# A change to a kernel

A Trainium2 kernel in Tile. Each change is traced through the code before it is run; then its result is given, and at the end why.

## The inputs

From the reference program:

~~~python
D_MODEL = 1024
BATCH = 1
SEQ = 2048
DEPTH = 1
D_MIX = 2 * D_MODEL
D_MLSTM = D_MIX // 2
NH_MLSTM = 8
DH_MLSTM = D_MLSTM // NH_MLSTM
MLSTM_CHUNK = 128
D_LRU = D_MIX - D_MLSTM
NB_LRU = 8
BS_LRU = D_LRU // NB_LRU
LRU_C = 8.0
CONV_W = 4
N_EXPERTS = 32
N_GROUPS = 8
EXPERTS_PER_GROUP = N_EXPERTS // N_GROUPS
TOP_K = 2
D_FF = D_MODEL // 2
MOE_BLOCK = 128
DEEPNORM_ALPHA = (2 * DEPTH) ** 0.25
DEEPNORM_BETA = (8 * DEPTH) ** -0.25
LN_EPS = 1e-5
N_IN = 4 * D_MLSTM + 2 * NH_MLSTM + 2 * D_LRU
IN_SPLITS = (2 * D_MLSTM, 3 * D_MLSTM, 4 * D_MLSTM, 4 * D_MLSTM + NH_MLSTM,
             4 * D_MLSTM + 2 * NH_MLSTM, 4 * D_MLSTM + 2 * NH_MLSTM + D_LRU)
kernel_name = "hymba_mlstm_rglru_deepnorm_grouped_moe"
~~~

The reference program's inputs, by name, type and shape:

~~~text
x: float32 [1, 2048, 1024]
c: float32 [1, 1024]
w_ada: float32 [1, 1024, 6144]
b_ada: float32 [1, 6144]
w_in: float32 [1, 1024, 6160]
b_in: float32 [1, 6160]
w_conv_m: float32 [1, 4, 2048]
b_conv_m: float32 [1, 2048]
mh_norm_g: float32 [1, 1024]
w_conv_r: float32 [1, 4, 1024]
b_conv_r: float32 [1, 1024]
w_a: float32 [1, 8, 128, 128]
b_a: float32 [1, 1024]
w_x: float32 [1, 8, 128, 128]
b_x: float32 [1, 1024]
lru_lambda: float32 [1, 1024]
lru_norm_g: float32 [1, 1024]
w_out: float32 [1, 2048, 1024]
w_router: float32 [1024, 32]
b_router: float32 [32]
w_gate: float32 [1, 32, 1024, 512]
w_up: float32 [1, 32, 1024, 512]
w_down: float32 [1, 32, 512, 1024]
ln_g: float32 [1, 2, 1024]
ln_b: float32 [1, 2, 1024]
~~~

## The kernel

This version passes the check below. Parts that the changes do not touch are left out, as marked.

~~~python
import math
import concourse.bass as bass
import concourse.tile as tile
from concourse import mybir
from concourse.masks import make_identity
F32 = mybir.dt.float32
F32R = mybir.dt.float32r
I32 = mybir.dt.int32
AF = mybir.ActivationFunctionType
ALU = mybir.AluOpType
PSUM = bass.MemoryType.PSUM
DRAM = bass.MemoryType.DRAM
P = 128
D = 1024
S = 2048
KD = D // P
NT = S // P
CH = 512
NCHUNK = S // CH
JC = CH // P
NH = 8
EPS = 1e-5
ALPHA = 2.0 ** 0.25
NE = 32
DFF = 512
BIG = 1e30
LROW = S // P * NE
GC0 = math.sqrt(2.0 / math.pi)
GC1 = GC0 * 0.044715
SQRT_DH = math.sqrt(128.0)
def bc(ap, shape):
    return ap.to_broadcast(shape)
class Slots:
    def __init__(self):
        self.n = 0
        self.pieces = {}
    def at(self, d, f):
        self.pieces.setdefault(self.n + d, []).append(f)
    def end(self):
        n = self.n
        self.n += 1
        for f in self.pieces.pop(n, []):
            f()
    def drain(self):
        while self.pieces:
            self.end()
def mixer_phase(tc, A, cn, y_dram, rows_dram, dec_dram, mods_dram):
    nc = tc.nc
    ident = cn["ident"]
    mask = cn["mask"]
    tri = cn["tri"]
    ones = cn["ones"]
    expm = cn["mhalf"]
    tiny = cn["tiny"]
    w_in = A["w_in"][0]
    import contextlib
    es = contextlib.ExitStack()
    with es:
        kp = es.enter_context(tc.tile_pool(name="kp", bufs=1, reuse_waits="tile"))
        sp = es.enter_context(tc.tile_pool(name="sp", bufs=4, reuse_waits="tile"))
        xp = es.enter_context(tc.tile_pool(name="xp", bufs=4, reuse_waits="tile"))
        ps = es.enter_context(tc.tile_pool(name="ps", bufs=1, space=PSUM, reuse_waits="tile"))
        start = tc.tile_pool(name="start", bufs=1, reuse_waits="tile")
        stp = start.__enter__()
        def mm(*a, **k):
            tc.keep_in_program_order(nc.tensor.matmul(*a, **k))
        def tpose(o, i, idn=ident):
            tc.keep_in_program_order(nc.tensor.transpose(o, i, idn))
        def X(shape=(P, D)):
            return xp.tile(list(shape), F32, tag="x", name="x")
        def T(tag, bufs=1, shape=(P, CH), dt=F32):
            return tp.tile(list(shape), dt, tag=tag, name=tag, bufs=bufs)
        def pacc():
            return ps.tile([P, CH], F32, tag="acc", name="acc", bufs=3)
        def ptr():
            return ps.tile([P, CH], F32, tag="tr", name="tr", bufs=2)
        stA = stp.tile([P, P], F32, name="stA")
# ... lines 78 to 83 left out
        def load_x(c):
            zt[c] = []
            for j in range(JC):
                x = X()
                r0 = c * CH + j * P
                nc.sync.dma_start(x, A["x"][0, r0:r0 + P, :])
                zt[c].append(x)
        def norm_x(c):
            for x in zt[c]:
                st = sp.tile([P, 2, 6], F32, tag="st", name="st")
                for i in range(2):
                    nc.vector.bn_stats(st[:, i, :], x[:, i * 512:(i + 1) * 512])
                mv = sp.tile([P, 2], F32, tag="mv", name="mv")
                nc.vector.bn_aggr(mv, st.rearrange("p a b -> p (a b)"))
                rs = sp.tile([P, 1], F32, tag="rs", name="rs")
                nc.vector.tensor_scalar(rs, mv[:, 1:2], EPS, None, ALU.add)
                nc.gpsimd.tensor_tensor(rs, rs, expm[:, 0:1], ALU.pow)
                nc.vector.tensor_scalar(x, x, mv[:, 0:1], rs, ALU.subtract, ALU.mult)
        load_x(0)
        wa_t = []
        for k in range(KD):
            wa = stp.tile([P, 2 * D], F32, tag="wa", name="wa", bufs=4)
            nc.sync.dma_start(wa, A["w_ada"][0, k * P:(k + 1) * P, 0:2 * D])
            wa_t.append(wa)
        stB = stp.tile([P, P], F32, name="stB")
# ... lines 109 to 114 left out
        colA = kp.tile([P, P], F32, name="colA")
        colB = kp.tile([P, P], F32, name="colB")
# ... lines 117 to 121 left out
        cc = kp.tile([P, KD], F32, name="cc")
        ch_ = sp.tile([P, KD], F32, tag="s8", name="ch_")
# ... lines 124 to 126 left out
        acc1 = stp.tile([P, 2 * D], F32, name="acc1")
        pm = kp.tile([P, 16], F32, name="pm")
# ... lines 129 to 142 left out
        sh1 = kp.tile([P, KD], F32, name="sh1")
        sc1 = kp.tile([P, KD], F32, name="sc1")
        nc.vector.tensor_add(sh1, pm[:, 0:8], colA[:, 104:112])
        nc.vector.scalar_tensor_tensor(sc1, pm[:, 8:16], 1.0, colA[:, 112:120], ALU.add, ALU.add)
        cwm = kp.tile([P, 64], F32, name="cwm")
        nc.vector.tensor_scalar(cwm, colA[:, 0:64], 0.5, None, ALU.mult)
        cbm = kp.tile([P, 16], F32, name="cbm")
        nc.vector.tensor_scalar(cbm, colB[:, 48:64], 0.5, None, ALU.mult)
        hbo = kp.tile([P, 8], F32, name="hbo")
# ... lines 152 to 154 left out
        hbg = kp.tile([P, 16], F32, name="hbg")
        nc.vector.tensor_scalar(hbg, colB[:, 72:88], 0.5, None, ALU.mult)
        def log1p_exp_neg_abs(x, z, p, w):
            nc.scalar.activation(z, x, AF.Abs)
            nc.scalar.activation(z, z, AF.Exp, scale=-1.0)
            nc.vector.tensor_scalar(p, z, 2.0, None, ALU.add)
            nc.vector.reciprocal(p, p)
            nc.vector.tensor_mul(z, z, p)
            nc.vector.tensor_mul(w, z, z)
            nc.vector.tensor_scalar(p, w, 1.0 / 17.0, None, ALU.mult)
            for q in (15, 13, 11, 9, 7, 5, 3):
                nc.vector.scalar_tensor_tensor(p, p, 1.0 / q, w, ALU.add, ALU.mult)
            nc.vector.scalar_tensor_tensor(z, p, 1.0, z, ALU.add, ALU.mult)
            nc.vector.tensor_scalar(z, z, 2.0, None, ALU.mult)
        lam = colA[:, 120:128]
        spz = kp.tile([P, 8], F32, name="spz")
        lp1 = sp.tile([P, 8], F32, tag="s8", name="lp1")
        lp2 = sp.tile([P, 8], F32, tag="s8", name="lp2")
# ... lines 173 to 175 left out
        sp2 = kp.tile([P, 8], F32, name="sp2")
        sp4 = kp.tile([P, 8], F32, name="sp4")
        nc.vector.tensor_scalar(sp2, spz, 2.0, None, ALU.mult)
        nc.vector.tensor_scalar(sp4, spz, -4.0, None, ALU.mult)
        cst = kp.tile([P, NH, 130], F32, name="cst")
        c4 = [None]
        hst = kp.tile([P, 8], F32, name="hst")
        halo = kp.tile([P, 24, 3], F32, name="halo")
# ... lines 184 to 186 left out
        for i in range(2):
            v_ = kp.tile([P, JC, 130], F32, name=f"vaug{i}")
            nc.gpsimd.memset(v_[:, :, 128:130], 1.0)
            vaug.append(v_)
        decb = kp.tile([P, 2, NH, JC], F32, name="decb")
        colsC = [kp.tile([P, JC, 24], F32, name=f"colsC{i}") for i in range(2)]
        gcar = kp.tile([NH, 1], F32, name="gcar")
        nc.gpsimd.memset(gcar, 0.0)
        bif = kp.tile([40, 1], F32, name="bif")
        nc.gpsimd.memset(bif, 0.0)
        stk = kp.tile([40, CH], F32, name="stk")
        nc.gpsimd.memset(stk, 0.0)
        wif = stp.tile([P, KD * 40], F32, name="wif").rearrange("p (k n) -> p k n", n=40)
        nc.gpsimd.memset(wif, 0.0)
        nc.sync.dma_start(wif[:, :, 0:8], w_in[:, 4096:4104].rearrange("(k p) n -> p k n", p=P))
        nc.sync.dma_start(wif[:, :, 32:40], w_in[:, 4104:4112].rearrange("(k p) n -> p k n", p=P))
        nc.sync.dma_start(bif[0:8], A["b_in"][0, 4096:4104].rearrange("(h o) -> h o", o=1))
        nc.sync.dma_start(bif[32:40], A["b_in"][0, 4104:4112].rearrange("(h o) -> h o", o=1))
        ifh = kp.tile([P, KD, 40], F32R, name="ifh")
        ifl = kp.tile([P, KD, 40], F32R, name="ifl")
        nc.scalar.activation(ifh, wif, AF.Copy)
        nc.vector.tensor_sub(ifl, wif, ifh.bitcast(F32))
        start.__exit__(None, None, None)
        tp = es.enter_context(tc.tile_pool(name="tp", bufs=1, reuse_waits="tile"))
        rp = es.enter_context(tc.tile_pool(name="rp", bufs=2, reuse_waits="tile"))
        wp = es.enter_context(tc.tile_pool(name="wp", bufs=5, reuse_waits="tile"))
        up = es.enter_context(tc.tile_pool(name="up", bufs=2, reuse_waits="tile"))
        uT = {}
        def emit_uT(c):
            uh = up.tile([P, KD, CH], F32R, tag="uh", name="uh")
            ul = up.tile([P, KD, CH], F32R, tag="ul", name="ul")
            uT[c] = (uh, ul)
            return [lambda ks=ks: emit_uT_k(c, ks) for ks in ((0, 1), (2, 3), (4, 5), (6, 7))]
        def emit_uT_k(c, ks):
            uh, ul = uT[c]
            for k in ks:
                t = ptr()
                for j in range(JC):
                    tpose(t[:, j * P:(j + 1) * P], zt[c][j][:, k * P:(k + 1) * P])
                u = T("th" if k % 2 else "y", 1 if k % 2 else 2)
                nc.scalar.activation(uh[:, k, :], t, AF.Identity, scale=sc1[:, k:k + 1], bias=sh1[:, k:k + 1])
                if c == 0 and k % 2 == 0:
                    nc.vector.tensor_scalar(u, t, sc1[:, k:k + 1], sh1[:, k:k + 1], ALU.mult, ALU.add)
                else:
                    nc.scalar.activation(u, t, AF.Identity, scale=sc1[:, k:k + 1], bias=sh1[:, k:k + 1])
                nc.vector.tensor_sub(ul[:, k, :], u, uh[:, k, :].bitcast(F32))
        LRU, HEAD = (4112, 5136), (0, 1024, 2048, 3072)
        order = [(LRU, 0), (LRU, 1), (HEAD, 0)] + [u for n in range(1, NH - 1) for u in ((HEAD, n), (LRU, n + 1))]
        order.append((HEAD, NH - 1))
        seq = [base + n * P for half in range(2) for bases, n in order for base in bases]
        wq = {}
        wstate = {"next": 0, "free": 5}
        def load_w(most=99):
            while wstate["free"] > 0 and wstate["next"] < min(len(seq), most):
                i = wstate["next"]
                col = seq[i]
                raw = rp.tile([P, KD, P], F32, tag="raw", name="raw")
                nc.sync.dma_start(raw, w_in[:, col:col + P].rearrange("(k p) n -> p k n", p=P))
                wh = wp.tile([P, KD, P], F32R, tag="wh", name="wh")
                wl = wp.tile([P, KD, P], F32R, tag="wl", name="wl")
                nc.scalar.activation(wh, raw, AF.Copy)
                nc.vector.tensor_sub(wl, raw, wh.bitcast(F32))
                wq[i] = (wh, wl)
                wstate["next"] += 1
                wstate["free"] -= 1
        def proj(wh, wl, c, m=P):
            uh, ul = uT[c]
            p = pacc()
            n = 0
            for k in range(KD):
                for a, b in ((wh, ul), (wh, uh), (wl, uh)):
                    mm(p[:m], a[:, k, :], b[:, k, :], start=(n == 0), stop=(n == 3 * KD - 1))
                    n += 1
            return p
        slots = Slots()
        at, end_slot = slots.at, slots.end
        def gates(c):
            p = proj(ifh, ifl, c, 40)
            ift = T("kw", 1)[0:40]
            nc.scalar.activation(ift, p[0:40], AF.Identity, bias=bif)
            cc_ = colsC[c % 2]
            r = {}
            def g1():
                t = ptr()[:, :JC * 40].rearrange("p (j n) -> p j n", n=40)
                for j in range(JC):
                    tpose(t[:, j, :], ift[:, j * P:(j + 1) * P], ident[:40, :40])
                r["i"] = t[:, :, 0:8]
                f = sp.tile([P, JC, NH], F32, tag="gf", name="gf", bufs=1)
                nc.vector.tensor_copy(f, t[:, :, 32:40])
                z, q, w = (sp.tile([P, JC, NH], F32, tag=x_, name=x_, bufs=1) for x_ in ("gz", "gq", "gw"))
                log1p_exp_neg_abs(f, z, q, w)
                nc.vector.scalar_tensor_tensor(f, f, 0.0, z, ALU.min, ALU.subtract)
                r["lf"] = f
            def g2():
                pb = ptr()[:, 480:480 + JC * NH].rearrange("p (j n) -> p j n", n=NH)
                mm(pb, tri, r["lf"], start=True, stop=True)
                ab = sp.tile([P, JC, 40], F32, tag="ab", name="ab", bufs=1)
                nc.vector.tensor_copy(ab[:, :, 8:40], bc(pb[:, :, None, :], [P, JC, 4, NH]))
                nc.vector.tensor_sub(ab[:, :, 0:8], r["i"], ab[:, :, 32:40])
                nc.vector.tensor_copy(cc_[:, :, 0:8], ab[:, :, 0:8])
                r["ab"] = ab
            def g3():
                t = ptr()
                for j in range(JC):
                    tpose(t[0:40, j * P:(j + 1) * P], r["ab"][:, j, :])
# ... lines 292 to 294 left out
                mp = sp.tile([NH, JC], F32, tag="mp", name="mp")
                nc.vector.tensor_copy(mp[:, 0:1], gcar)
                for j in range(JC):
                    js = slice(j * P, (j + 1) * P)
                    e_ = (j + 1) * P
                    nc.vector.tensor_tensor_scan(g[:, js], ones[0:NH], a[:, js], mp[:, j:j + 1], ALU.mult, ALU.max)
                    nxt = mp[:, j + 1:j + 2] if j < JC - 1 else gcar
                    nc.vector.tensor_add(nxt, g[:, e_ - 1:e_], b[:, e_ - 1:e_])
                g3_ = g.rearrange("h (j t) -> h j t", t=P)
                nc.sync.dma_start(rows_dram[0, :, c * CH:(c + 1) * CH], g)
                wi = T("y", 2)[0:NH]
                nc.vector.tensor_sub(wi.rearrange("h (j t) -> h j t", t=P), bc(mp[:, :, None], [NH, JC, P]), g3_)
                nc.scalar.activation(wi, wi, AF.Exp)
                nc.sync.dma_start(rows_dram[1, :, c * CH:(c + 1) * CH], wi)
                dc = sp.tile([NH, JC], F32, tag="dc", name="dc")
                nc.vector.tensor_sub(dc, mp, g[:, P - 1:CH:P])
                nc.scalar.activation(dc, dc, AF.Exp)
                nc.sync.dma_start(dec_dram[c], dc)
                nc.sync.dma_start(decb[:, c % 2], dec_dram[c:c + 1].to_broadcast([P, NH, JC]))
                nc.vector.tensor_sub(a.rearrange("h (j t) -> h j t", t=P),
                                     a.rearrange("h (j t) -> h j t", t=P), bc(g3_[:, :, P - 1:P], [NH, JC, P]))
                nc.scalar.activation(stk[0:8], a, AF.Exp)
                nc.vector.tensor_add(b, b, g)
                nc.scalar.activation(stk[32:40], b, AF.Exp, scale=-1.0)
            def g4():
                t = ptr()[:, :JC * 40].rearrange("p (j n) -> p j n", n=40)
                for j in range(JC):
                    tpose(t[:, j, :], stk[:, j * P:(j + 1) * P], ident[:40, :40])
                nc.vector.tensor_copy(cc_[:, :, 8:16], t[:, :, 0:8])
                nc.vector.tensor_scalar(cc_[:, :, 16:24], t[:, :, 32:40], SQRT_DH, None, ALU.mult)
            at(1, g1)
            at(4, g2)
            at(5, g3)
            at(7, g4)
            end_slot()
        def conv(x, w0, w1, w2, w3, bias, tag):
            y = T(tag, 2)
            nc.gpsimd.tensor_scalar(y, x[:, 0:CH], w0, bias, ALU.mult, ALU.add)
            for s_, w in ((1, w1), (2, w2), (3, w3)):
                op = nc.vector.scalar_tensor_tensor(y, x[:, s_:s_ + CH], w, y, ALU.mult, ALU.add)
            tc.keep_in_program_order(op)
            return y
        def evac_halo(p, hi, bias, tag):
            x = T(tag, 1, (P, CH + 4))
            nc.vector.tensor_copy(x[:, 0:3], halo[:, hi, :])
            nc.scalar.activation(x[:, 3:3 + CH], p, AF.Identity, bias=bias)
            nc.vector.tensor_copy(halo[:, hi, :], x[:, CH:CH + 3])
            return x
        def head(h, c, W):
            cc_ = colsC[c % 2]
            cs_ = slice(c * CH, (c + 1) * CH)
            va = vaug[c % 2]
            gB = T("gB", 2)
            nc.sync.dma_start(gB, rows_dram[0, h:h + 1, cs_].to_broadcast([P, CH]))
            wB = T("wB", 2)
            nc.sync.dma_start(wB, rows_dram[1, h:h + 1, cs_].to_broadcast([P, CH]))
            qk = {}
            for nm in ("q", "k"):
                p = proj(*W[nm][:2], c)
                W[nm][2]()
                n = h if nm == "q" else 8 + h
                xx = evac_halo(p, n, colB[:, n:n + 1], "x" + nm)
                y = conv(xx, cwm[:, n:n + 1], cwm[:, 16 + n:17 + n], cwm[:, 32 + n:33 + n],
                         cwm[:, 48 + n:49 + n], cbm[:, n:n + 1], "cv" + nm)
                th = T("th", 1)
# ... lines 360 to 387 left out
            def p1():
# ... lines 389 to 397 left out
                sc = ps.tile([P, CH], F32, tag="sc", name="sc", bufs=1)
# ... lines 399 to 402 left out
            def p2():
                for pr in range(JC // 2):
                    cu = ps.tile([P, 2, 130], F32, tag="pair", name="pair", bufs=2)
# ... lines 406 to 416 left out
            def p3():
                for pr in range(JC // 2):
                    nm_ = ps.tile([P, 2, 130], F32, tag="pair", name="pair", bufs=2)
# ... lines 420 to 426 left out
                    mv = sp.tile([P, 2, 2], F32, tag="mv2", name="mv2")
                    for jj in range(2):
                        st = sp.tile([P, 6], F32, tag="st1", name="st1")
                        nc.vector.bn_stats(st, nm_[:, jj, 0:P])
                        nc.vector.bn_aggr(mv[:, jj, :], st)
                    dd = sp.tile([P, 2], F32, tag="dd", name="dd")
# ... lines 433 to 442 left out
            def p4():
                t = ptr()
                for j in range(JC):
                    tpose(t[:, j * P:(j + 1) * P], hn[:, j * P:(j + 1) * P])
                y = T("y", 2)
                nc.vector.scalar_tensor_tensor(y, o, 1.0, t, ALU.add, ALU.mult)
                nc.sync.dma_start(y_dram[h, :, cs_], y)
            at(0, p1)
            at(1, p2)
            at(2, p3)
            at(4, p4)
            end_slot()
        def lru(b, c, W):
# ... lines 456 to 460 left out
            xx = evac_halo(p, 16 + b, colB[:, 32 + b:33 + b], "xr")
            w = lambda k: colA[:, 64 + 8 * k + b:65 + 8 * k + b]
            xc = conv(xx, w(0), w(1), w(2), w(3), colB[:, 64 + b:65 + b], "xc")
            end_slot()
# ... lines 465 to 473 left out
            nc.vector.scalar_tensor_tensor(g, g2, 1.0, g, ALU.add, ALU.mult)
            def q1():
                pr_ = pacc()
                mm(pr_, wab[:, 0, :], xc, start=True, stop=True)
# ... lines 478 to 483 left out
                t = T("l3", 1)
                nc.scalar.activation(t, thr, AF.Tanh, scale=sp2[:, b:b + 1], bias=sp2[:, b:b + 1])
                nc.scalar.activation(thr, thr, AF.Exp, scale=sp4[:, b:b + 1], bias=sp4[:, b:b + 1])
                nc.vector.scalar_tensor_tensor(t, thr, 1.0, t, ALU.add, ALU.mult)
                nc.gpsimd.tensor_scalar(thr, t, -1.0, 1.0, ALU.mult, ALU.add)
                nc.vector.scalar_tensor_tensor(t, t, 2.0, t, ALU.subtract, ALU.mult)
                nc.scalar.activation(t, t, AF.Sqrt, scale=-0.25, bias=tiny)
                nc.vector.scalar_tensor_tensor(thi, thi, 1.0, xc, ALU.add, ALU.mult)
                nc.vector.tensor_mul(thi, thi, t)
                nc.vector.tensor_tensor_scan(t, thr, thi, hst[:, b:b + 1], ALU.mult, ALU.add)
                nc.vector.tensor_copy(hst[:, b:b + 1], t[:, CH - 1:CH])
                nc.vector.tensor_mul(g, g, t)
            hn = T("hn", 1)
            def q2():
                t1 = ptr()
                for j in range(JC):
                    tpose(t1[:, j * P:(j + 1) * P], g[:, j * P:(j + 1) * P])
                nc.scalar.activation(hn, t1, AF.Square)
                ss = sp.tile([P, JC], F32, tag="ss", name="ss")
                nc.vector.tensor_reduce(ss, hn.rearrange("p (j e) -> p j e", e=P), mybir.AxisListType.X, ALU.add)
                nc.vector.tensor_scalar(ss, ss, 1.0 / P, 4.0 * EPS, ALU.mult, ALU.add)
                nc.gpsimd.tensor_tensor(ss, ss, expm[:, 0:JC], ALU.pow)
                nc.vector.tensor_mul(hn.rearrange("p (j e) -> p j e", e=P), t1.rearrange("p (j e) -> p j e", e=P),
                                     bc(ss[:, :, None], [P, JC, P]))
            def q3():
                t2 = ptr()
                for j in range(JC):
                    tpose(t2[:, j * P:(j + 1) * P], hn[:, j * P:(j + 1) * P])
                y = T("y", 2)
                nc.scalar.activation(y, t2, AF.Copy)
                nc.sync.dma_start(y_dram[8 + b, :, c * CH:(c + 1) * CH], y)
            at(1, q1)
            at(4, q2)
            at(6, q3)
            end_slot()
        def ada_part(i):
            acc = X()
            was = {}
            def load(k):
                if k < KD:
                    was[k] = X()
                    nc.sync.dma_start(was[k], A["w_ada"][0, k * P:(k + 1) * P, (2 + i) * D:(3 + i) * D])
            def step(k):
                load(k + 2)
                wa = was.pop(k)
                if k == 0:
                    op = nc.vector.tensor_scalar(acc, wa, cc[:, 0:1], None, ALU.mult)
                else:
                    op = nc.vector.scalar_tensor_tensor(acc, wa, cc[:, k:k + 1], acc, ALU.mult, ALU.add)
                tc.keep_in_program_order(op)
            def row():
                row = X()[0:1]
                nc.sync.dma_start(row, A["b_ada"][:, (2 + i) * D:(3 + i) * D])
                for q in range(2):
                    p = pacc()
                    mm(p[0:1], ones[:, 0:1], acc[:, q * CH:(q + 1) * CH], start=True, stop=True)
                    nc.vector.tensor_add(row[:, q * CH:(q + 1) * CH], row[:, q * CH:(q + 1) * CH], p[0:1])
                if i == 2:
                    nc.vector.tensor_scalar(row, row, 1.0, None, ALU.add)
                nc.sync.dma_start(mods_dram[i:i + 1], row)
            load(0)
            load(1)
            for k in range(KD):
                at(k, lambda k=k: step(k))
            at(KD, row)
        for f in emit_uT(0):
            f()
        load_w(2)
        load_x(1)
        load_w()
        norm_x(1)
        wi_ = [0]
        def take(names, last):
            W = {}
            for nm in names:
                i = wi_[0]
                wi_[0] += 1
                def done():
                    if last[0]:
                        wstate["free"] += 1
                        load_w()
                W[nm] = (*wq.pop(i), done)
            return W
        def unit(f, idx, cs, names):
            last = [False]
            W = take(names, last)
            for n, c in enumerate(cs):
                last[0] = (n == len(cs) - 1)
                yield
                f(idx, c, W)
        for half in range(2):
            cs = (2 * half, 2 * half + 1)
            for q, f in enumerate(emit_uT(1) if half == 0 else ()):
                at(min(q + 1, 3), f)
            gates(cs[0])
            for q, f in enumerate(emit_uT(3) if half == 1 else ()):
                at(q, f)
            two = [unit(lru, n, cs, ("x", "g")) for n in range(2)]
            for u in two + two:
                next(u)
            gates(cs[1])
            for u in two + two:
                next(u, None)
            for n, (bases, i) in enumerate(order[2:]):
                if bases is LRU:
                    units = unit(lru, i, cs, ("x", "g"))
                else:
                    units = unit(head, i, cs, ("q", "k", "v", "o"))
                for k, _ in enumerate(units):
                    if half == 0 and n == len(order) - 3 and k == 1:
                        for q, f in enumerate(emit_uT(2)):
                            at(q, f)
                if half == 0 and n in (2, 4, 6, 8):
                    ada_part(n // 2 - 1)
                if half == 0 and n == len(order) - 5:
                    load_x(2)
                    norm_x(2)
            if half == 0:
                load_x(3)
                norm_x(3)
        slots.drain()
def out_phase(tc, A, cn, y_dram, mods_dram, z_dram, u2_dram, lists):
    nc = tc.nc
    ident, ones, tri, expm, gcol = (cn[k] for k in ("ident", "ones", "tri", "mhalf", "gcol"))
    from contextlib import ExitStack
    with ExitStack() as es:
        kp = es.enter_context(tc.tile_pool(name="kp2", bufs=1, reuse_waits="tile"))
        xp = es.enter_context(tc.tile_pool(name="xp2", bufs=3, reuse_waits="tile"))
        tp = es.enter_context(tc.tile_pool(name="tp2", bufs=2, reuse_waits="tile"))
        sp = es.enter_context(tc.tile_pool(name="sp2", bufs=2, reuse_waits="tile"))
        rp = es.enter_context(tc.tile_pool(name="rp2", bufs=2, reuse_waits="tile"))
        wob = es.enter_context(tc.tile_pool(name="wob", bufs=1, reuse_waits="tile"))
        woa = es.enter_context(tc.tile_pool(name="woa", bufs=1, reuse_waits="tile"))
        ps = es.enter_context(tc.tile_pool(name="ps2", bufs=2, space=PSUM, reuse_waits="tile"))
        slots = Slots()
        def mm(*a, **k):
            tc.keep_in_program_order(nc.tensor.matmul(*a, **k))
        def tpose(o, i, idn=ident):
            tc.keep_in_program_order(nc.tensor.transpose(o, i, idn))
        woh = [None] * 16
        wol = [None] * 16
        for m in range(16):
            pool = wob if m < 2 else woa
            woh[m] = pool.tile([P, D], F32R, name=f"woh{m}")
            wol[m] = pool.tile([P, D], F32R, name=f"wol{m}")
        order = list(range(15, -1, -1))
        def X(name):
            return xp.tile([P, D], F32, tag="x", name=name)
        def load_wo(m):
            raw = X("raw")
            nc.sync.dma_start(raw, A["w_out"][0, m * P:(m + 1) * P, :])
            nc.scalar.activation(woh[m], raw, AF.Copy, scale=gcol[:, m:m + 1])
            nc.vector.scalar_tensor_tensor(wol[m], raw, gcol[:, m:m + 1], woh[m].bitcast(F32),
                                           ALU.mult, ALU.subtract)
        ysp = {}
        def load_y(t):
            hs = {}
            for q in (1, 0):
                raw = rp.tile([P, 8, P], F32, tag="yr", name="yr", bufs=2)
                nc.sync.dma_start(raw, y_dram[8 * q:8 * q + 8, :, t * P:(t + 1) * P].rearrange("k p t -> p k t"))
                h = rp.tile([P, 8, P], F32R, tag="yh", name="yh", bufs=3)
                lo = rp.tile([P, 8, P], F32R, tag="yl", name="yl", bufs=3)
                nc.scalar.activation(h, raw, AF.Copy)
                nc.vector.tensor_sub(lo, raw, h.bitcast(F32))
                hs[q] = (h, lo)
            ysp[t] = hs
# ... lines 650 to 655 left out
        for nm, src in (("g1", mods_dram[0:1]), ("sh2", mods_dram[1:2]), ("sc2", mods_dram[2:3]),
                        ("lg", A["ln_g"][0, 0:1]), ("lb", A["ln_b"][0, 0:1])):
            rowt[nm] = kp.tile([P, D], F32, name="row_" + nm)
# ... lines 659 to 661 left out
        wr = kp.tile([P, KD, NE], F32, name="wr")
        brow = kp.tile([P, NE], F32, name="brow")
        nc.sync.dma_start(wr, A["w_router"].rearrange("(k p) n -> p k n", p=P))
        nc.sync.dma_start(brow, A["b_router"].rearrange("(o n) -> o n", o=1).to_broadcast([P, NE]))
        it8 = kp.tile([P, 8], F32, name="it8")
        it32 = kp.tile([P, NE], F32, name="it32")
        nc.gpsimd.iota(it8, pattern=[[1, 8]], base=0, channel_multiplier=0, allow_small_or_imprecise_dtypes=True)
        nc.gpsimd.iota(it32, pattern=[[1, NE]], base=0, channel_multiplier=0, allow_small_or_imprecise_dtypes=True)
        it8b = kp.tile([P, 8], F32, name="it8b")
        it32b = kp.tile([P, NE], F32, name="it32b")
        nc.vector.tensor_scalar(it8b, it8, 64.0, None, ALU.add)
        nc.vector.tensor_scalar(it32b, it32, 64.0, None, ALU.add)
        macc = kp.tile([P, NE], F32, name="macc")
        nc.gpsimd.memset(macc, -1.0 / P)
        src = kp.tile([P, NT, 2, 2], F32, name="src")
        nc.gpsimd.iota(src[:, :, :, 0], pattern=[[P, NT], [0, 2]], base=-S, channel_multiplier=1,
                       allow_small_or_imprecise_dtypes=True)
        def rstd(mv, eps):
            rs = sp.tile([P, 1], F32, tag="rs", name="rs")
            nc.vector.tensor_scalar(rs, mv[:, 1:2], eps, None, ALU.add)
            nc.gpsimd.tensor_tensor(rs, rs, expm[:, 0:1], ALU.pow)
            return rs
        def stats(x, eps):
            st = sp.tile([P, 2, 6], F32, tag="st", name="st")
            for i in range(2):
                nc.vector.bn_stats(st[:, i, :], x[:, i * 512:(i + 1) * 512])
            mv = sp.tile([P, 2], F32, tag="mv", name="mv")
            nc.vector.bn_aggr(mv, st.rearrange("p a b -> p (a b)"))
            return mv, rstd(mv, eps)
        def project(t):
            x = X("x")
            nc.sync.dma_start(x, A["x"][0, t * P:(t + 1) * P, :])
            po = [ps.tile([P, CH], F32, tag=f"po{n}", name=f"po{n}", bufs=2) for n in range(2)]
            hs = ysp.pop(t)
            for i, m in enumerate(order):
                h, lo = hs[m // 8]
# ... lines 698 to 705 left out
                if i in (3, 7, 11):
                    slots.end()
            u = X("u2")
            for n in range(2):
# ... lines 710 to 720 left out
            r = {}
            slots.at(3, lambda: route1(t, u, r))
            slots.at(4, lambda: route2(t, r))
            slots.at(5, lambda: route3(t, r))
            slots.at(7, lambda: route4(t, r))
            slots.end()
        def route1(t, u, r):
            uT = tp.tile([P, KD, P], F32, tag="u2T", name="u2T", bufs=2)
            for q in range(2):
                pt = ps.tile([P, CH], F32, tag="tr", name="tr", bufs=2)
                for k in range(4):
                    kk = 4 * q + k
                    tpose(pt[:, k * P:(k + 1) * P], u[:, kk * P:(kk + 1) * P])
                nc.scalar.activation(uT[:, 4 * q:4 * q + 4, :], pt.rearrange("p (k t) -> p k t", t=P), AF.Copy)
            r["uT"] = uT
        def route2(t, r):
            pr = ps.tile([P, CH], F32, tag="rt", name="rt", bufs=2)
            for k in range(KD):
                mm(pr[:, 0:NE], r["uT"][:, k, :], wr[:, k, :], start=(k == 0), stop=(k == KD - 1))
            aff = sp.tile([P, NE], F32, tag="aff", name="aff")
            nc.scalar.activation(aff, pr[:, 0:NE], AF.Sigmoid)
            r["pr"], r["aff"] = pr, aff
        def route3(t, r):
            aff = r["aff"]
            sel = sp.tile([P, NE], F32, tag="sel", name="sel")
            nc.vector.tensor_add(sel, aff, brow)
            v = sel.rearrange("p (g b) -> p g b", b=2)
            hi = sp.tile([P, 16], F32, tag="hi", name="hi")
            lo = sp.tile([P, 16], F32, tag="lo", name="lo")
            nc.vector.tensor_max(hi, v[:, :, 0], v[:, :, 1])
            nc.vector.tensor_tensor(lo, v[:, :, 0], v[:, :, 1], ALU.min)
            h2 = hi.rearrange("p (g a) -> p g a", a=2)
            l2 = lo.rearrange("p (g a) -> p g a", a=2)
            gs = sp.tile([P, 8], F32, tag="gs", name="gs")
            g2 = sp.tile([P, 8], F32, tag="g2", name="g2")
            g3 = sp.tile([P, 8], F32, tag="g3", name="g3")
            nc.vector.tensor_max(gs, h2[:, :, 0], h2[:, :, 1])
            nc.vector.tensor_tensor(g2, h2[:, :, 0], h2[:, :, 1], ALU.min)
            nc.vector.tensor_max(g3, l2[:, :, 0], l2[:, :, 1])
            nc.vector.tensor_max(g2, g2, g3)
            nc.vector.tensor_add(gs, gs, g2)
            def first(vals, n, it, itb, tag, m=None):
                if m is None:
                    m = sp.tile([P, 1], F32, tag="m" + tag, name="m" + tag)
                c = sp.tile([P, n], F32, tag="c" + tag, name="c" + tag)
                nc.vector.tensor_reduce(m, vals, mybir.AxisListType.X, ALU.max)
                nc.vector.tensor_scalar(c, vals, m, -64.0, ALU.is_ge, ALU.mult)
                nc.vector.tensor_add(c, c, itb)
                nc.vector.tensor_reduce(m, c, mybir.AxisListType.X, ALU.min)
                nc.vector.tensor_scalar(c, it, m, None, ALU.is_equal)
                return c
            og = first(gs, 8, it8, it8b, "g")
            nc.vector.tensor_scalar(og, og, 1.0, BIG, ALU.subtract, ALU.mult)
            nc.vector.tensor_add(sel.rearrange("p (g e) -> p g e", e=4), sel.rearrange("p (g e) -> p g e", e=4),
                                 bc(og[:, :, None], [P, 8, 4]))
            places = sp.tile([P, 2], F32, tag="places", name="places")
# ... lines 777 to 779 left out
            M = sp.tile([P, NE], F32, tag="M", name="M")
            nc.vector.tensor_add(M, o1, o2)
            r["M"], r["o"], r["i"] = M, (o1, o2), places
            gt = sp.tile([P, 2], F32, tag="gt", name="gt")
            tmp = sp.tile([P, NE], F32, tag="tmp", name="tmp")
# ... lines 785 to 787 left out
            den = sp.tile([P, 1], F32, tag="den", name="den")
# ... lines 789 to 791 left out
        def route4(t, r):
# ... lines 793 to 795 left out
            q = sp.tile([P, 2], F32, tag="q", name="q")
            for j, o in enumerate(r["o"]):
                tmp = sp.tile([P, NE], F32, tag="tmp", name="tmp")
# ... lines 799 to 801 left out
            qi = sp.tile([P, 2], I32, tag="qi", name="qi")
            nc.vector.tensor_copy(qi, q)
            nc.vector.tensor_scalar(qi, qi, P - 1, None, ALU.bitwise_and)
            lo = sp.tile([P, 2], F32, tag="qlo", name="qlo")
            nc.vector.tensor_copy(lo, qi)
            ri = sp.tile([P, 2], I32, tag="ri", name="ri")
# ... lines 808 to 814 left out
        zero = tp.tile([P, D], F32, tag="u2T", name="zero", bufs=2)
# ... lines 816 to 819 left out
        for t in range(NT):
            if t + 1 < NT:
                load_y(t + 1)
            project(t)
        slots.drain()
        pc = ps.tile([P, CH], F32, tag="rt", name="rt", bufs=2)
        mm(pc[:, 0:NE], ones, macc, start=True, stop=True)
        nc.vector.tensor_scalar(cn["cnt"], pc[:, 0:NE], 1.0, None, ALU.add)
def moe_phase(tc, A, cn, u2_dram, lists, z_dram, mods_dram, nstat=4):
    nc = tc.nc
    ident, cnt = cn["ident"], cn["cnt"]
    SPL, LATE = 15, 9
    RAW, AHEAD = 39 - 2 * SPL, SPL - 12
    order = [4 * (i % 8) + i // 8 for i in range(NE)]
    from contextlib import ExitStack
    with ExitStack() as es:
        tp = es.enter_context(tc.tile_pool(name="tp3", bufs=1, reuse_waits="tile"))
        sp = es.enter_context(tc.tile_pool(name="sp3", bufs=1, reuse_waits="tile"))
        wp = es.enter_context(tc.tile_pool(name="wp3", bufs=SPL, reuse_waits="tile"))
        ps = es.enter_context(tc.tile_pool(name="ps3", bufs=3, space=PSUM, reuse_waits="tile"))
        keep = tc.keep_in_program_order
        def mm(*a, **k):
            keep(nc.tensor.matmul(*a, **k))
        def tpose(o, i, idn=ident):
            keep(nc.tensor.transpose(o, i, idn))
        def copy(o, i, scale=1.0):
            keep(nc.scalar.activation(o, i, AF.Copy, scale=scale))
        def sub(o, a, b):
            keep(nc.vector.tensor_sub(o, a, b))
# ... lines 849 to 851 left out
        def load(upto):
            while nload[0] < min(upto, 12 * NE):
                e, i = divmod(nload[0], 12)
                e = order[e]
                t = wp.tile([P, D], F32, tag="raw", name="raw", bufs=RAW)
# ... lines 857 to 864 left out
        def high(e, *ks):
            if e < NE:
                for i in ks:
                    i += 12 * e
                    h = wp.tile([P, D], F32R, tag="wh", name="wh", bufs=SPL)
                    copy(h, raws[i])
                    ws[i] = [h]
        def low(e, *ks):
            if e < NE:
                for i in ks:
                    i += 12 * e
                    lo = wp.tile([P, D], F32R, tag="wl", name="wl", bufs=SPL)
                    sub(lo, raws.pop(i), ws[i][0].bitcast(F32))
                    ws[i].append(lo)
                    load(i + 1 + RAW)
        NB = nstat * NE
        spare = sp.tile([P, 1], F32, name="spare")
        nc.gpsimd.iota(spare, pattern=[[0, 1]], base=S, channel_multiplier=1, allow_small_or_imprecise_dtypes=True)
        def entries(src, n, tag):
            ls = []
            for j in range(2):
                l = sp.tile([P, n, 2], F32, tag=f"l{j}" + tag, name=f"l{j}")
                (nc.sync, nc.scalar)[j].dma_start(l, src(j))
                ls.append(l)
            nc.vector.tensor_add(ls[0], ls[0], ls[1])
            rows = sp.tile([P, 2, n], I32, tag="rows" + tag, name="rows")
            nc.vector.tensor_scalar(rows[:, 1, :], ls[0][:, :, 0], spare, None, ALU.add)
            nc.vector.tensor_scalar(rows[:, 0, :], rows[:, 1, :], S - 1, None, ALU.bitwise_and)
            return rows, ls[0][:, :, 1]
        lv = [ls.rearrange("(p f) c -> p f c", p=P) for ls in lists]
        rows_b, gate_b = entries(lambda j: lv[j][:, 0:NB, :], NB, "")
        nblk = sp.tile([P, NE], I32, name="nblk", bufs=1)
        nc.vector.tensor_scalar(nblk, cnt, P - 1, None, ALU.add)
        nc.vector.tensor_scalar(nblk, nblk, 7, None, ALU.arith_shift_right)
        g2row = tp.tile([P, D], F32, name="g2row")
        nc.sync.dma_start(g2row, mods_dram[3:4].to_broadcast([P, D]))
        def gather(row, xg):
            keep(nc.gpsimd.indirect_dma_start(out=xg, out_offset=None, in_=u2_dram,
                                              in_offset=bass.IndirectOffsetOnAxis(ap=row, axis=0)))
            return xg
        def fetch(e, b, xg, v=""):
            i = b * NE + e
            return (gate_b[:, i:i + 1], rows_b[:, 1, i:i + 1]), gather(rows_b[:, 0, i:i + 1], xg), v
        def fetch_at(i, xg):
            rows, gate = entries(lambda j: lv[j][:, bass.ds(i, 1), :], 1, "d")
            return (gate, rows[:, 1, :]), gather(rows[:, 0, :], xg), "i"
        def turn(f):
            at, xg, v = f
            xh = tp.tile([P, KD, P], F32R, tag="xh" + v, name="xh", bufs=1)
            xl = tp.tile([P, KD, P], F32R, tag="xl" + v, name="xl", bufs=1)
            pts = {}
            def step(q):
                pt = ps.tile([P, CH], F32, tag="tr", name="tr", bufs=3)
                for k in range(4):
                    kk = 4 * q + k
                    tpose(pt[:, k * P:(k + 1) * P], xg[:, kk * P:(kk + 1) * P])
                pts[q] = pt.rearrange("p (k t) -> p k t", t=P)
            def out(q):
                k4 = slice(4 * q, 4 * q + 4)
                copy(xh[:, k4, :], pts[q])
                sub(xl[:, k4, :], pts[q], xh[:, k4, :].bitcast(F32))
            return (at, xh, xl), step, out
        def turned(f):
            t, step, out = turn(f)
            step(0)
            step(1)
            out(0)
            out(1)
            return t
        def block(e, f, nxt=None, first=False):
            (gate, row), xh, xl = f
            qs = slice(0, DFF // 2), slice(DFF // 2, DFF)
            parts = (xh, 0), (xl, 0), (xh, 1)
            def ffn(pp, i0, c, n, ks=range(KD)):
                a, b = parts[n]
                for k in ks:
                    w = ws[12 * e + i0 + k // 2][b]
                    mm(pp[:, 0:c.stop - c.start], a[:, k, :], w[:, (k % 2) * DFF + c.start:(k % 2) * DFF + c.stop],
                       start=(n == 0 and k == 0), stop=(n == 2 and k == KD - 1))
            def hid(q):
                keep(nc.vector.tensor_mul(th[:, qs[q]], th[:, qs[q]], pu[q][:, 0:DFF // 2]))
            def hid_t(q):
                for k in range(qs[q].start, qs[q].stop, P):
                    tpose(pth[:, k:k + P], th[:, k:k + P])
                copy(hh[:, qs[q]], pth[:, qs[q]])
                sub(hl[:, qs[q]], pth[:, qs[q]], hh[:, qs[q]].bitcast(F32))
            def down(k):
                dh, dl = ws[12 * e + 8 + k]
                ks = slice(k * P, (k + 1) * P)
                for a, b in ((hh, dh), (hh, dl), (hl, dh)):
                    for n in range(2):
                        mm(pd[n], a[:, ks], b[:, n * CH:(n + 1) * CH], start=(k == 0 and b is dh and a is hh),
                           stop=(k == 3 and a is hl))
            th = tp.tile([P, DFF], F32, tag="th", name="th")
            hh = tp.tile([P, DFF], F32R, tag="hh", name="hh")
            hl = tp.tile([P, DFF], F32R, tag="hl", name="hl")
# ... lines 961 to 964 left out
            pg, *pu = (lambda: [ps.tile([P, CH], F32, tag=t, name="pgu", bufs=n) for t, n in tags])()
            for ks in (range(4), range(4, KD)):
                for n in range(3):
                    ffn(pg, 0, slice(0, DFF), n, ks)
            keep(nc.scalar.activation(th, pg, AF.Silu))
            if first:
# ... lines 971 to 977 left out
            pth = ps.tile([P, CH], F32, tag="tr", name="tr", bufs=3)
# ... lines 979 to 987 left out
            pd = [ps.tile([P, CH], F32, tag="pd", name="pd", bufs=2) for _ in range(2)]
# ... lines 989 to 1005 left out
            yo = tp.tile([P, D], F32, tag="yo" if first else "yoi", name="yo")
            for n in range(2):
# ... lines 1008 to 1010 left out
                else:
                    keep(nc.vector.scalar_tensor_tensor(yo[:, ns], pd[n], gate, g2row[:, ns], ALU.mult, ALU.mult))
            return nxt, (yo, row, first and e + 1 < NE)
        def narrow(e, f):
            (gate, row), xg, v = f
            H = P // 2
            lo, hi = slice(0, H), slice(H, P)
            x2 = tp.tile([P, KD, P], F32R, tag="xh" + v, name="x2", bufs=1)
            part = tp.tile([P, D], F32, tag="xl" + v, name="part", bufs=1)[lo]
            gate2 = sp.tile([P, 1], F32, tag="gate2", name="gate2")
            copy(gate2[hi], gate[lo])
            def split(o, pt):
                copy(o[:, :, lo], pt)
                sub(o[:, :, hi], pt, o[:, :, lo].bitcast(F32))
            for k4 in (slice(0, 4), slice(4, 8)):
                pt = ps.tile([P, CH], F32, tag="tr", name="tr", bufs=3)[:, 0:4 * H]
# ... lines 1027 to 1029 left out
                split(x2[:, k4, :], pt.rearrange("p (k t) -> p k t", t=H))
            def ffn(pp, i0, c, mid=None):
                for k in range(KD):
                    if mid and k == 4:
                        mid()
                    for b in range(2):
                        w = ws[12 * e + i0 + k // 2][b]
                        mm(pp[:, 0:c.stop - c.start], x2[:, k, :], w[:, (k % 2) * DFF + c.start:(k % 2) * DFF + c.stop],
                           start=(k + b == 0), stop=(k + b == KD))
            def fold(o, pp, w):
                copy(w, pp[hi])
                keep(nc.vector.tensor_add(o, pp[lo], w))
            th = tp.tile([P, DFF], F32, tag="th", name="th")[lo]
            h2 = tp.tile([P, 4, P], F32R, tag="hh", name="h2")
            cs = slice(0, DFF // 2), slice(DFF // 2, DFF)
            pd = [ps.tile([P, CH], F32, tag="pd", name="pd", bufs=2) for _ in range(2)]
            def hid_t(q):
                pt = ps.tile([P, CH], F32, tag="tr", name="tr", bufs=3)
                for k in range(2):
                    c = (2 * q + k) * P
                    tpose(pt[:, k * H:(k + 1) * H], th[:, c:c + P], ident[lo, lo])
                split(h2[:, 2 * q:2 * q + 2, :], pt[:, 0:P].rearrange("p (k t) -> p k t", t=H))
            def down(k):
                for b in range(2):
                    for n in range(2):
                        mm(pd[n], h2[:, k, :], ws[12 * e + 8 + k][b][:, n * CH:(n + 1) * CH],
                           start=(k + b == 0), stop=(k + b == 4))
            for q, c in enumerate(cs):
                pg = ps.tile([P, CH], F32, tag="gui", name="pg", bufs=1)
                pu = ps.tile([P, CH], F32, tag="tr", name="pu", bufs=3)
                ffn(pg, 0, c)
                fold(th[:, c], pg[:, 0:DFF // 2], part[:, c])
                keep(nc.scalar.activation(th[:, c], th[:, c], AF.Silu))
                ffn(pu, 4, c, (lambda: hid_t(0)) if q else None)
                fold(part[:, c], pu[:, 0:DFF // 2], part[:, DFF + c.start:DFF + c.stop])
                keep(nc.vector.tensor_mul(th[:, c], th[:, c], part[:, c]))
# ... lines 1066 to 1070 left out
            yo = tp.tile([P, D], F32, tag="yoi", name="yo")[lo]
            for n in range(2):
                ns = slice(n * CH, (n + 1) * CH)
                copy(part[:, ns], pd[n][hi], scale=gate2[hi])
                keep(nc.vector.scalar_tensor_tensor(yo[:, ns], pd[n][lo], gate[lo], part[:, ns], ALU.mult, ALU.add))
            return yo, row[lo], True
        def store(o):
            yo, row, scale = o
            if scale:
                keep(nc.gpsimd.tensor_mul(yo, yo, g2row[0:yo.shape[0]]))
            keep(nc.gpsimd.indirect_dma_start(out=z_dram, out_offset=bass.IndirectOffsetOnAxis(ap=row, axis=0),
                                              in_=yo, in_offset=None, compute_op=ALU.add))
        def rows_tile(v=""):
            return tp.tile([P, D], F32, tag="xg" + v, name="xg", bufs=2 if v else 1)
# ... lines 1085 to 1089 left out
        for i in range(NE):
# ... lines 1091 to 1094 left out
            def both():
                f = fetch(order[i + 2], 0, xn) if i + 2 < NE else None
                store(o)
                return f
            def more(b, f, xs):
                with tc.If(n > b * P + P // 2) as wide:
# ... lines 1101 to 1120 left out
def last_phase(tc, A, cn, z_dram, out):
# ... lines 1122 to 1124 left out
    with ExitStack() as es:
        kp = es.enter_context(tc.tile_pool(name="kp4", bufs=1, reuse_waits="tile"))
        tp = es.enter_context(tc.tile_pool(name="tp4", bufs=6, reuse_waits="tile"))
        sp = es.enter_context(tc.tile_pool(name="sp4", bufs=4, reuse_waits="tile"))
        rowt = {}
        for nm, src in (("lg", A["ln_g"][0, 1:2]), ("lb", A["ln_b"][0, 1:2])):
            rowt[nm] = kp.tile([P, D], F32, name="row_" + nm)
            nc.sync.dma_start(rowt[nm], src.to_broadcast([P, D]))
        for t in range(NT):
            ts = slice(t * P, (t + 1) * P)
            x = tp.tile([P, D], F32, tag="x", name="x")
            nc.sync.dma_start(x, z_dram[ts, :])
            nmu = sp.tile([P, 1], F32, tag="nmu", name="nmu")
            ss = sp.tile([P, 1], F32, tag="ss", name="ss")
            junk = tp.tile([P, D], F32, tag="junk", name="junk", bufs=2)
            nc.scalar.activation(junk, x, AF.Copy, scale=-1.0 / D, accum_out=nmu)
            junk = tp.tile([P, D], F32, tag="junk", name="junk", bufs=2)
            nc.scalar.activation(junk, x, AF.Square, bias=nmu, accum_out=ss)
            rs = sp.tile([P, 1], F32, tag="rs", name="rs")
# ... lines 1144 to 1148 left out
def program(tc, A, out):
    from contextlib import ExitStack
    with ExitStack() as es:
        cp = es.enter_context(tc.tile_pool(name="cp", bufs=1, reuse_waits="tile"))
        dp = es.enter_context(tc.tile_pool(name="dp", bufs=1, space=DRAM))
        cn = consts(tc, cp)
        y_dram = dp.tile([16, P, S], F32, name="y_dram")
        rows_dram = dp.tile([2, NH, S], F32, name="rows_dram")
        dec_dram = dp.tile([NCHUNK, NH, JC], F32, name="dec_dram")
        mods_dram = dp.tile([4, D], F32, name="mods_dram")
        z_dram = dp.tile([S + P, D], F32, name="z_dram")
        u2_dram = dp.tile([S, D], F32, name="u2_dram")
        lists = [dp.tile([P * LROW, 2], F32, name=f"list{j}") for j in range(2)]
# ... lines 1162 to 1165 left out
def consts(tc, cp):
    nc = tc.nc
    cn = {}
    ident = cp.tile([P, P], F32, name="ident")
    make_identity(nc, ident)
    ones = cp.tile([P, P], F32, name="ones")
    nc.gpsimd.memset(ones, 1.0)
    mask = cp.tile([P, P], F32, name="mask")
# ... lines 1174 to 1176 left out
    tri = cp.tile([P, P], F32, name="tri")
# ... lines 1178 to 1180 left out
    mhalf = cp.tile([P, 8], F32, name="mhalf")
    nc.gpsimd.memset(mhalf, -0.5)
    tiny = cp.tile([P, 1], F32, name="tiny")
    nc.gpsimd.memset(tiny, 1e-34)
    cn["gcol"] = cp.tile([P, 16], F32, name="gcol")
    cn["cnt"] = cp.tile([P, NE], I32, name="cnt")
    cn.update(ident=ident, ones=ones, mask=mask, mhalf=mhalf, tiny=tiny)
    return cn
_INS = ["x", "c", "w_ada", "b_ada", "w_in", "b_in", "w_conv_m", "b_conv_m", "mh_norm_g", "w_conv_r", "b_conv_r",
        "w_a", "b_a", "w_x", "b_x", "lru_lambda", "lru_norm_g", "w_out", "w_router", "b_router",
        "w_gate", "w_up", "w_down", "ln_g", "ln_b"]
def kernel(**inputs):
# ... lines 1193 to 1197 left out
    for name in _INS:
        a = np.ascontiguousarray(inputs[name])
        arrays[f"in_{name}_dram"] = a
        A[name] = nc.dram_tensor(f"in_{name}_dram", a.shape, mybir.dt.from_np(a.dtype), kind="ExternalInput").ap()
    out = nc.dram_tensor("out_0_dram", (1, S, D), F32, kind="ExternalOutput").ap()
    with tile.TileContext(nc) as tc:
        program(tc, A, out)
    r = run_bass_kernel_spmd(nc, [arrays], core_ids=[0])
    return r.results[0]["out_0_dram"]
~~~

## The check

Each version is built for the chip and then run in the instruction-level simulator with its race detector on. The run must end, and the outputs must be finite and agree with the reference within bounds. A version can fail by a data race, a semaphore race, a deadlock, NaN or inf, wrong values, a read of memory that it has not written, or a refusal by the build. The simulator fills memory that was never written with NaN and refuses most reads of bytes that still belong to an earlier tile. Tile gives a tile its slot at its first write; tiles of one tag take their slots in the order in which the code first writes them, while other ready work may be reordered; a deadlock over slots is found when the kernel is built. The race detector takes semaphore waits and drains, with what follows from them, as order. Queue order serves between TensorE's matmuls and transposes, except in the row-tile case below; on another engine it does not order a compute instruction's write after an earlier compute instruction's read, whatever the distance. It also counts as data races, when nothing orders them, two engines on one PSUM bank and 32-partition quadrant, reads included; two matmuls from different row tiles of one tiling mode into one bank and quadrant; and two Pool instructions in which different Q7 cores both read or both write the same 16 partitions, the cores being counted from each operand's start partition. A wait on an engine's compute instruction covers its earlier compute instructions. Most reads of SBUF or PSUM bytes last written under another tensor's name are refused, padding included.

## Change 1, to the kernel above

~~~diff
--- before.py
+++ after.py
@@ -36,6 +36,9 @@
         self.pieces = {}
     def at(self, d, f):
         self.pieces.setdefault(self.n + d, []).append(f)
+    def mid(self):
+        for f in self.pieces.pop(self.n - 0.5, []):
+            f()
     def end(self):
         n = self.n
         self.n += 1
@@ -43,6 +46,7 @@
             f()
     def drain(self):
         while self.pieces:
+            self.mid()
             self.end()
 def mixer_phase(tc, A, cn, y_dram, rows_dram, dec_dram, mods_dram):
     nc = tc.nc
@@ -216,7 +220,7 @@
             uh = up.tile([P, KD, CH], F32R, tag="uh", name="uh")
             ul = up.tile([P, KD, CH], F32R, tag="ul", name="ul")
             uT[c] = (uh, ul)
-            return [lambda ks=ks: emit_uT_k(c, ks) for ks in ((0, 1), (2, 3), (4, 5), (6, 7))]
+            return [lambda k=k: emit_uT_k(c, (k,)) for k in range(KD)]
         def emit_uT_k(c, ks):
             uh, ul = uT[c]
             for k in ks:
@@ -257,6 +261,8 @@
                 for a, b in ((wh, ul), (wh, uh), (wl, uh)):
                     mm(p[:m], a[:, k, :], b[:, k, :], start=(n == 0), stop=(n == 3 * KD - 1))
                     n += 1
+                if k == KD // 2 - 1:
+                    slots.mid()
             return p
         slots = Slots()
         at, end_slot = slots.at, slots.end
@@ -325,7 +331,7 @@
             at(1, g1)
             at(4, g2)
             at(5, g3)
-            at(7, g4)
+            at(9, g4)
             end_slot()
         def conv(x, w0, w1, w2, w3, bias, tag):
             y = T(tag, 2)
@@ -512,9 +518,9 @@
                 y = T("y", 2)
                 nc.scalar.activation(y, t2, AF.Copy)
                 nc.sync.dma_start(y_dram[8 + b, :, c * CH:(c + 1) * CH], y)
-            at(1, q1)
-            at(4, q2)
-            at(6, q3)
+            at(1.5, q1)
+            at(4.5, q2)
+            at(6.5, q3)
             end_slot()
         def ada_part(i):
             acc = X()
@@ -574,10 +580,10 @@
         for half in range(2):
             cs = (2 * half, 2 * half + 1)
             for q, f in enumerate(emit_uT(1) if half == 0 else ()):
-                at(min(q + 1, 3), f)
+                at(1.5 + q / 2, f)
             gates(cs[0])
             for q, f in enumerate(emit_uT(3) if half == 1 else ()):
-                at(q, f)
+                at(0.5 + q / 2, f)
             two = [unit(lru, n, cs, ("x", "g")) for n in range(2)]
             for u in two + two:
                 next(u)
@@ -592,7 +598,7 @@
                 for k, _ in enumerate(units):
                     if half == 0 and n == len(order) - 3 and k == 1:
                         for q, f in enumerate(emit_uT(2)):
-                            at(q, f)
+                            at(q / 2, f)
                 if half == 0 and n in (2, 4, 6, 8):
                     ada_part(n // 2 - 1)
                 if half == 0 and n == len(order) - 5:
~~~

### Trace

1. The diff, in order.
 - `Slots.mid` pops the list under key `self.n - 0.5`. `drain` calls `mid` before each `end`.
 - `emit_uT` returns eight one-k pieces instead of four two-k pieces. Each touches `ptr()` (tag "tr", 2 banks), tag "th" or "y", and `uh[:, k, :]`, `ul[:, k, :]`.
 - `proj` calls `slots.mid()` after k == 3.
 - `g4` moves from distance 7 to 9 (reads `stk`, writes `colsC`).
 - `q1`, `q2`, `q3` move to 1.5, 4.5 and 6.5.
 - The `emit_uT(1)` pieces go to 1.5 + q/2.
 - The `emit_uT(3)` pieces go to 0.5 + q/2.
 - The `emit_uT(2)` pieces go to q/2.

2. The slot arithmetic. `end` with `self.n` = n pops key n after raising `self.n` to n + 1. A half key m + 0.5 is popped by `mid` when `self.n` = m + 1, so it falls in the middle of the projection that follows the end of slot m. Halves are exact in binary, and the float 4.0 finds the same dictionary entry as the int 4. In `drain` with `self.n` = n, `mid` takes n - 0.5 and `end` takes n, so no remaining key is skipped. A half key would be stranded, and `drain` would loop for ever, only if some slot had no `proj`. `gates` has one `proj` per slot. In `lru` the names "x" and "g" give two projections for the two printed `end_slot()` calls; the `proj` lines themselves are left out.

3. `mid` inside an open accumulation. Does a piece run in the middle damage `p`? `p` is one "acc" bank, since [P, 512] fp32 is 2 KiB. A piece's transposes go to a "tr" bank, and `q1` takes two more "acc" tiles, of a tag with three banks. The Trainium skill's PSUM page states that `first_mm` clears bits only in the bank it writes, on the quadrants it writes. Different live tiles occupy different banks, so the partial sum survives. Tag order follows code order: `p` is first written before `q1`'s tiles. This closes.

4. `g4` at 9. `gates(0)` runs with n = 0, so `g3` runs at key 5 and `g4` at key 9. `gates(1)` runs at n = 5, so its `g3` rewrites `stk` at key 10, after the read at 9, and its `g4` runs at 14. The first head takes slots 10 to 13 for chunk 0 (one slot for each of four projections) and 14 to 17 for chunk 1. The `p1` pieces land at 13 and 17, later than 9 and 14. Part of `head` is left out, but chunk 0 starts after key 9. The printed order holds.

5. The `q` pieces at halves. Take an `lru` whose second slot is N, followed by another `lru` with second slot N + 2. `q1` runs at n = N + 2 in the middle of the "g" projection; by then the next `xc` has been written, in the other of two buffers. The buffer being read would be rewritten by the third unit, at slot N + 3. `hn` has one buffer: the first unit's `q3` has key N + 6.5, and the second unit's `q2` has key N + 2 + 4.5 = N + 6.5. The list holds `q3` first, because it was registered first, so the read is emitted before the rewrite. This closes.

6. `emit_uT(2)`. It is registered before the last head of half 0 on its second chunk, at n = N. That head's four projections fill slots N to N + 3. Keys run N, N + 0.5, up to N + 3.5. The q = 7 piece, at N + 3.5, runs when `self.n` = N + 4, in the middle of the projection of `gates(2)`, after k = 3 and before k = 7 is read. It is in time, barely: k = 0 to 6 are written by the end of slot N + 3. This closes by half a slot, and sets the measure for the other two calls.

7. `emit_uT(1)`. Is every k written before `gates(1)` reads it? Registration is at n = 0, so the keys for k = 0 to 7 are 1.5, 2, 2.5, 3, 3.5, 4, 4.5, 5. By hand:
 - `gates(0)`: proj at n = 0, end pops 0, n = 1.
 - `for u in two + two: next(u)`: the first two calls stop at the first `yield`; the next two run `lru(0, 0)` and `lru(1, 0)`.
 - `lru(0, 0)`: the first end pops 1 (n = 2); the second proj's `mid` pops 1.5 (k = 0); the end pops 2 (k = 1), n = 3.
 - `lru(1, 0)`: `mid` pops 2.5 (k = 2); the end pops 3 (k = 3); `mid` pops 3.5 (k = 4); the end pops 4 (k = 5), n = 5.
 - `gates(1)`: `proj(ifh, ifl, 1, 40)` at n = 5 reads k = 0 to 3; `mid` pops 4.5 (k = 6); then it reads k = 4, 5, 6 and 7.
 The k = 7 piece has key 5, popped by `end_slot()` on the last line of `gates(1)`, after the whole projection.

8. Does any other line write `uh[:, 7, :]` of chunk 1 before that? `emit_uT` only calls `up.tile`; the sole writers are the `activation` and `tensor_sub` in `emit_uT_k`. Before the diff the last piece, (6, 7), was at key 3, two slots before `gates(1)`. Could a left-out `end_slot` in `lru` raise n further? That would take another slot without a projection behind it. The old half 1 schedule, `at(q, f)` with keys m to m + 3, fills exactly the four slots of two `lru` calls, which agrees with two each. The count stands on the printed calls.

9. `emit_uT(3)` has the same fault. It is registered after `gates(2)` at n = m, so keys are m + 0.5 to m + 4. Two `lru` calls use m to m + 3, and `gates(3)` projects at n = m + 4, where `mid` pops m + 3.5 (k = 6). k = 7, at m + 4, comes after the projection. There the slot holds chunk 1's bytes.

10. The form of the failure. The matmuls `mm(p[:m], a[:, 7, :], b[:, 7, :])` for chunk 1 come first in program order, so no dependency on the later write can arise; Tile orders the write after the read. The tile has its slot from k = 0. Its k = 7 columns hold never-written bytes, or bytes of the closed `start` pool's tiles. Either is an illegal read on every schedule, met before any NaN could reach an output.

11. Weighing. The mid-projection pieces, `g4` and the `q` distances close. The two half-step series that end at 5 and m + 4 overrun the gate projection by half a slot. The certain first fault is the read of `uh` and `ul` at k = 7 in `gates(1)`. The remaining doubt is the left-out part of `lru`. The forecast is a refused read of unwritten or foreign bytes.

Verdict before the run: it reads memory that it has not written, or goes out of bounds (chance of passing: 6 in 100).

### Result

The version read memory that it had not written, or went out of bounds.

~~~text
RuntimeError: Attempt to read data for sbuf tensor ul_458 (id: 113) accessed memory that's uninitialized
~~~

## Trying a fix

Steps 7 and 9 found this fault. The refused `ul_458` (id: 113) is a `ul` tile, and `ul` is the moving operand of each k's first matmul. Both series must end half a slot sooner, so that `mid` emits k = 7 before it is read.

~~~diff
--- before.py
+++ after.py
@@ -581,8 +581,8 @@
             cs = (2 * half, 2 * half + 1)
             for q, f in enumerate(emit_uT(1) if half == 0 else ()):
-                at(1.5 + q / 2, f)
+                at(1 + q / 2, f)
             gates(cs[0])
             for q, f in enumerate(emit_uT(3) if half == 1 else ()):
-                at(0.5 + q / 2, f)
+                at(q / 2, f)
             two = [unit(lru, n, cs, ("x", "g")) for n in range(2)]
             for u in two + two:
~~~

The keys become 1 to 4.5 and m to m + 3.5, so `mid` in `gates(1)` and `gates(3)` emits k = 7 before its matmuls, the spacing `emit_uT(2)` already has. No tile is added. Odd pieces now write tag "th" in mid-projection; a left-out holder of that tag could deadlock. Also, the k = 7 piece of `emit_uT(2)` follows `load_x(3)` in code, though that order has already built. A pass is likely. Chance of passing: 83 in 100.

The patched version passed the check.

The run confirms that the build and the simulator accept k = 7 emitted by `mid` inside the gate projections; the patched version was not run on a chip. The patch cures the fault and keeps the eight half-step pieces, the later `g4` and the `q` distances. It gives up half a slot of delay in two series. The second changed line was not tested alone, so only the code shows its need.

## Why change 1 failed

The deciding rule comes from `Slots` and `proj`: `end` runs the pieces under key n only after slot n's projection has been emitted, while `mid` runs those under n - 0.5 inside it, ahead of k = 4 to 7. Before the change the keys ended at 3 and m + 3, so every piece was emitted before the gate projection began, at m + 3 only just before it.

A chip would be harmed (not run): the gate projection would multiply whatever bytes lie there.

The trace in hindsight. Step 7 decided it. Step 9's second fault is real in the code, though no run shows it; the patched version lacks it, ending at m + 3.5. Step 6's half-slot margin stands unaltered in the patched version, which now gives the other two calls the same margin, and that version passed. Steps 2, 7 and 8 leaned on the left-out part of `lru` for two projections per call; the message and the pass agree with that count. Step 10 left open unwritten bytes or those of the `start` pool; the message says uninitialized.

To carry over. When work is cut into more pieces on a finer slot schedule, compute the last piece's key and compare it with the slot whose projection reads that piece. A whole key equal to that slot runs after the projection, while half a slot earlier falls inside it.
